# A change to a kernel

A Trainium2 kernel in raw Bass. Each change is traced through the code before it is run; then its result is given, and at the end why.

## The inputs

From the reference program:

~~~python
D_MODEL = 1024
BATCH = 1
SEQ = 256
DEPTH = 1
CHUNK = 64
N_HEADS_A = 4
HEAD_DIM_A = 64
WIDTH_A = N_HEADS_A * 2 * HEAD_DIM_A
Q_BLOCK = 128
N_HEADS_B = 8
HEAD_DIM_B = 64
WIDTH_B = N_HEADS_B * HEAD_DIM_B
N_PREV_CHUNKS = 8
REL_CLIP = 128
IN_COLS = 3 * WIDTH_A + 3 * WIDTH_B + 2 * D_MODEL
N_EXPERTS = 32
TOP_K = 4
D_FF = 1024
SWIGLU_ALPHA = 1.702
SWIGLU_LIMIT = 7.0
EXPERT_BLOCK = 128
DEEPNORM_ALPHA = (2 * DEPTH) ** 0.25
DEEPNORM_BETA = (8 * DEPTH) ** -0.25
LN_EPS = 1e-5
DEPTH_2 = 2
CONV_DIM = D_MODEL // 2
CONV_WIDTH = 3
HG_HEADS = 4
HG_DK = 128
HG_DV = (D_MODEL // 2) // HG_HEADS
HG_FDIM = HG_HEADS * HG_DK
HG_WIDTH = HG_HEADS * HG_DV
SB_HEADS = 16
SB_HEAD_DIM = D_MODEL // SB_HEADS
SB_WIDTH = SB_HEADS * SB_HEAD_DIM
D_FF_2 = 4 * D_MODEL
N_EVEN = (DEPTH_2 + 1) // 2
N_ODD = DEPTH_2 // 2
AB_IN = 3 * CONV_DIM + 2 * HG_FDIM + 2 * HG_WIDTH
AB_MIX = CONV_DIM + HG_WIDTH
EPS = 1e-6
_drawn_inputs = setup_inputs
def setup_inputs(seed=0):
    out = dict(first_inputs(seed))
    for name, value in second_inputs(seed + 1).items():
        if name != "x":
            out[name + "_2"] = value
    return out
def setup_inputs(seed=0):
    import zlib
    import numpy as np
    out = dict(_drawn_inputs(seed))
    spreads = {}
    factors = {'b_gate': 8.0,
     'lambda_q1': 24.707,
     'lambda_k1': 3.845,
     'lambda_q2': 4.682,
     'lambda_k2': 6.963,
     'subln_w': 5.234,
     'rel_bias': 8.0,
     'w_branch_b': 2.9,
     'b_router': 8.0,
     'b_exp_in': 8.0,
     'b_exp_out': 8.0,
     'norm_mix_2': 4.687,
     'norm_mlp_2': 23.16,
     'hg_norm_2': 64.0,
     'lb_logits_2': 7.597,
     'q_norm_2': 200.0,
     'k_norm_2': 200.0,
     'w_qkv_2': 8.0,
     'w_out_c_2': 8.0}
    for name, (base, spread) in spreads.items():
        noise = np.random.default_rng([zlib.crc32(name.encode()), seed]).standard_normal(out[name].shape)
        drawn = base * np.exp(spread * noise) if base else spread * noise
        out[name] = __import__('jax').numpy.asarray(drawn.astype(out[name].dtype))
    for name, factor in factors.items():
        out[name] = (out[name] * factor).astype(out[name].dtype)
    return out
~~~

## The kernel

This version passes the check below. Parts that the changes do not touch are left out, as marked.

~~~python
import math
from contextlib import ExitStack
import concourse.bass as bass
import concourse.mybir as mybir
F32 = mybir.dt.float32
F32R = mybir.dt.float32r
I32 = mybir.dt.int32
ALU = mybir.AluOpType
ACT = mybir.ActivationFunctionType
AX = mybir.AxisListType.X
ds = bass.ds
P = 128
D = 1024
S = 256
TT = S // P
KT = D // P
COLS = 512
CK = 4
# ... lines 19 to 32 left out
E = 32
TOPK = 4
CAP = 64
# ... lines 36 to 44 left out
    def sem(self, name):
        return self.ctx.enter_context(self.nc.semaphore(name))
# ... lines 47 to 57 left out
def make_experts(c):
# ... lines 59 to 61 left out
    c.choice = c.sb("choice", [P, TT, 2, CAP], ctx=c.moe)
# ... lines 63 to 65 left out
    c.acts = c.sb("acts", [P, KT, CAP], ctx=c.moe)
# ... lines 67 to 73 left out
    whole = c.raw[:, :, :, :].rearrange("p (s r) k n -> p s (r k n)", r=2)
# ... lines 75 to 83 left out
def make(nc, ctx, dram):
# ... lines 85 to 95 left out
    c.rs = c.sb("rs", [P, TT])
    c.spill = c.sb("spill", [1, PASSES * E + 1], I32)
    c.psum = ctx.enter_context(nc.psum_tensor("banks", [P, 8, COLS], F32))
    c.bank = [c.psum[:, b, :] for b in range(8)]
# ... lines 100 to 114 left out
    c.mod_stored = c.sem("mod_stored")
# ... lines 116 to 122 left out
def load_chunk(c, sp, n, slot, src, whole=False):
# ... lines 124 to 138 left out
def split_low_half(c, dve, n, h, done):
    rows = slice(h * CK // 2, (h + 1) * CK // 2)
    dve.wait_ge(c.high_ready, n + 1)
    dve.tensor_tensor(c.wl[:, n % RING, rows], c.raw[:, n % RING, rows], c.wh[:, n % RING, rows].bitcast(F32),
                      ALU.subtract).then_inc(done, 1)
def multiply_by_tiles(c, pe, n, k0, first_banks, last_banks, xh=None, xl=None):
    xh, xl = xh or c.xth, xl or c.xtl
    for m in range(TT):
        toks = slice(m * P, m * P + P)
        for chunk, banks in ((n, first_banks), (n + 1, last_banks)):
            pe.wait_ge(c.low_ready, chunk + 1)
            for k in range(CK):
                for j, (x, w) in enumerate(((xh, c.wh), (xh, c.wl), (xl, c.wh))):
                    mm = pe.matmul(banks[m][:, :], x[:, k0 + k, toks], w[:, chunk % RING, k], start=False,
                                   stop=k == CK - 1 and j == 2, skip_group_check=True)
            mm.then_inc(c.tile_used if m == 0 else c.used, 1)
def multiply_rows(c, pe, n, slot, k0, banks, first, last, xh=None, xl=None, long=False, turn=None,
# ... lines 156 to 158 left out
    for k in ks:
        if turn is not None and k % 2 == 0:
            pe.wait_ge(c.xl_ready, turn + (k0 + k) // 2 + 1)
        for m in range(len(banks)):
            toks = slice(m * P, m * P + P)
            for j, (x, w) in enumerate(((xh, c.wh), (xh, c.wl), (xl, c.wh))):
                mm = pe.matmul(banks[m][:, :], x[:, k0 + k, toks], w[:, slot, k],
                               start=first and k == 0 and j == 0, stop=last and k == CK - 1 and j == 2,
                               skip_group_check=long)
    if ks[-1] == CK - 1:
        mm.then_inc(c.used, 1)
def multiply_tile(c, pe, n, slot, k0, bank, m, first, done=None, last=True, turn=None):
    pe.wait_ge(c.low_ready, n + 1)
    toks = slice(m * P, m * P + P)
    for k in range(CK):
        if turn is not None and k % 2 == 0:
            pe.wait_ge(c.xl_ready, turn + FOR_ROWS.index((m, (k0 + k) // 2)) + 1)
        for j, (x, w) in enumerate(((c.xth, c.wh), (c.xth, c.wl), (c.xtl, c.wh))):
            mm = pe.matmul(bank[:, :], x[:, k0 + k, toks], w[:, slot, k], start=first and k == 0 and j == 0,
                           stop=last and k == CK - 1 and j == 2, skip_group_check=True)
    if done is not None:
        mm.then_inc(done, 1)
def multiply_cols(c, pe, n, slot, k0, banks, first, last, xh=None, xl=None, turn=None, ready=(1, 2, 3, 4), half=None):
    xh, xl = xh or c.xth, xl or c.xtl
    pe.wait_ge(half or c.low_ready, 1 if half else n + 1)
    for k in range(CK):
# ... lines 185 to 188 left out
        for b in range(COLS // P):
            out = banks[b // 2][:, (b % 2) * S:(b % 2) * S + S]
            cols = slice(b * P, b * P + P)
            for j, (w, x) in enumerate(((c.wh, xh), (c.wh, xl), (c.wl, xh))):
                mm = pe.matmul(out, w[:, slot, k, cols], x[:, k0 + k, :],
                               start=first and k == 0 and j == 0 and b % 2 == 0,
                               stop=last and k == CK - 1 and j == 2, skip_group_check=True)
    mm.then_inc(c.used, 1)
# ... lines 197 to 200 left out
def root_act(c, act, v):
    act.wait_ge(c.rv_ready, v + 1)
    act.activation(c.rs[:, :], c.rv[:, :], ACT.Sqrt).then_inc(c.rs_ready, 1)
def ready_roots_act(c, act):
    act.activation(c.rs[:, :], c.rs[:, :], ACT.Sqrt)
def layer_norm_dve(c, dve, v, x, gain, shift):
# ... lines 207 to 219 left out
    for m in range(TT):
        last = dve.scalar_tensor_tensor(x[:, m], x[:, m], c.rs[:, m:m + 1], shift, ALU.mult, ALU.add)
# ... lines 222 to 241 left out
def turn_dve(c, dve, v, banks, kt=KT, at=0):
    for b in range(kt // 2):
        dve.wait_ge(c.xh_ready, v + b + 1)
        part = slice(at + 2 * b, at + 2 * b + 2)
# ... lines 246 to 250 left out
PANELS = 6 * D // COLS
GIVEN = 8
GIVEN_IN = (0, 0, 0, 0, 1, 1, 2, 1, 2, 1)
class ModPart:
    def __init__(self, c, layer, first, count, bank, rows, sums, name):
        self.layer, self.first, self.count, self.bank = layer, first, count, bank
        self.chunks = PANEL * count
        self.W = c.chunk
        c.parts += 1
        self.stored = 16 * c.parts
        self.number = c.parts
        self.sums = sums
        self.rows = rows
# ... lines 264 to 271 left out
GROUP = 32
# ... lines 273 to 278 left out
def keep_busy(c, pe, bank, count):
    for _ in range(count):
        pe.matmul(bank[:, 0:P], c.ident[:, :], c.ident[:, :], start=True, stop=True, skip_group_check=True)
def mod_product(c, pe, part, j, rows):
    p, h = j // PANEL, j % PANEL
    for k in range(CK):
        mm = pe.matmul(c.bank[part.bank][k * GROUP:k * GROUP + GROUP, :],
                       c.silu[:, h * CK + k, PANELS - 1 - p:PANELS - 1 - p + GROUP],
                       rows[:, k], start=j == part.given and (k > 0 or part.given == 0),
                       stop=j == part.chunks - 1, skip_group_check=True)
    return mm
# ... lines 290 to 299 left out
def mod_bias_load(c, act, part):
    lo = part.first * COLS
    act.dma_start(part.rows, c.dram["ada_b_2"][part.layer, lo:lo + part.count * COLS].rearrange(
        "(j n) -> j n", n=COLS)).then_inc(part.loaded, 16)
def mod_bias_dve(c, dve, part):
    dve.wait_ge(c.folded, part.number)
    dve.wait_ge(part.loaded, 16)
    dve.tensor_tensor(part.rows, c.bank[part.bank][0:part.count, :], part.rows, ALU.add).then_inc(part.done, 1)
def mod_turn_pe(c, pe, part, n):
    pe.wait_ge(part.done, 1)
    for b in range(COLS // P):
        t = pe.transpose(c.bank[part.bank][:, b * part.count:(b + 1) * part.count], part.rows[:, b * P:b * P + P],
                         c.ident[0:part.count, 0:part.count])
    t.then_inc(c.mod_turned, 1)
def mod_keep_dve(c, dve, part, n):
    dve.wait_ge(c.mod_turned, n + 1)
    blocks = COLS // P
    cols = c.mod_cols[:, part.layer, part.first * blocks:(part.first + part.count) * blocks]
    dve.tensor_copy(cols.rearrange("p (j b) -> p b j", b=blocks),
                    c.bank[part.bank][:, 0:blocks * part.count].rearrange("p (b j) -> p b j", b=blocks)
                    ).then_inc(c.mod_kept, 1)
def mod_store_act(c, act, part):
    act.wait_ge(part.done, 1)
    row = part.layer * PANELS + part.first
    act.dma_start(c.mod_rows[row:row + part.count, :], part.rows).then_inc(c.mod_stored, 16)
# ... lines 325 to 329 left out
def phase_in(c):
# ... lines 331 to 333 left out
    after = panels * 2
# ... lines 335 to 370 left out
    with ExitStack() as local, nc.Block() as block:
# ... lines 372 to 471 left out
        def _(act):
# ... lines 473 to 496 left out
            for p in range(6, panels - 1):
                act.wait_ge(evacuated, p + 1)
                cols = slice((p - 6) * COLS, (p - 5) * COLS)
                act.activation(c.gates[:, :, cols], c.gates[:, :, cols], ACT.Sigmoid)
        @block.vector
        def _(dve):
# ... lines 503 to 515 left out
            for m in range(TT):
                dve.tensor_scalar(c.x[:, m], c.x[:, m], c.mv[:, m, 0:1], c.rs[:, m:m + 1], ALU.subtract, ALU.mult
                                  ).then_inc(normed, 1)
            split_low(c, dve, W, 0)
            for b in range(KT // 2):
# ... lines 521 to 523 left out
                part = slice(2 * b, 2 * b + 2)
# ... lines 525 to 550 left out
            for p in range(panels):
# ... lines 552 to 580 left out
                for b in range(2):
# ... lines 582 to 588 left out
                    else:
                        g = slice((p - 6) * COLS, (p - 5) * COLS)
# ... lines 591 to 629 left out
def phase_attend(c):
# ... lines 631 to 647 left out
    with ExitStack() as local:
# ... lines 649 to 658 left out
        norm = c.qka[:, :, :, :].rearrange("p j h s -> p j (h s)")
        part = c.first_part = ModPart(c, 0, 0, FIRST_MOD, 7, c.acts[0:FIRST_MOD, :, :].rearrange("p k s -> p (k s)"), a[:, 0].rearrange("p j s -> p (j s)"), "mod0a_")
        part.early = part.given = GIVEN
        W, after = part.W, part.chunks - GIVEN
        @block.sync
        def _(sp):
# ... lines 665 to 676 left out
            for j, name in enumerate(("ln1_g", "ln1_b")):
                sp.dma_start(norm[:, j, :], d[name][0].partition_broadcast(P)).then_inc(c.ln_loaded, 16)
        @block.tensor
        def _(pe):
            def scores(u):
# ... lines 682 to 685 left out
                for j in range(2):
                    half = slice(j * 64, j * 64 + 64)
                    out = c.bank[2 * (u % 2) + j][:, 0:S]
                    mm = pe.matmul(out, qk[half, 0, h, m * P:m * P + P], qk[half, 1, h, :],
                                   start=True, stop=True)
                mm.then_inc(scored, 1)
# ... lines 692 to 700 left out
            def mix(u):
# ... lines 702 to 705 left out
                for j in range(1 if u < diff else 2):
                    for k in range(TT):
                        wt = at[:, u % 2, (2 * j + k) * P:(2 * j + k) * P + P]
                        if u < diff:
                            mm = pe.matmul(c.bank[6][:, 0:P], wt, c.va[:, k, h * P:h * P + P],
                                           start=k == 0, stop=k == 1)
                        else:
                            v0 = (2 * h + j) * 64
                            mm = pe.matmul(c.bank[6][:, j * 64:j * 64 + 64], wt, c.vb[:, k, v0:v0 + 64],
                                           start=k == 0, stop=k == 1)
                mm.then_inc(mixed, 1)
            scores(0)
            pe.wait_ge(c.silu_step, 2)
            for u in range(units + 2):
# ... lines 720 to 722 left out
                if u >= units:
                    keep_busy(c, pe, c.bank[0], 6 if u == units else 2)
# ... lines 725 to 730 left out
            keep_busy(c, pe, c.bank[2], 5)
# ... lines 732 to 739 left out
        def _(act):
            act.wait_ge(c.gates_ready, 1)
            cols = slice(2 * D - COLS, 2 * D)
            act.activation(c.gates[:, :, cols], c.gates[:, :, cols], ACT.Sigmoid).then_inc(c.gated, 1)
# ... lines 744 to 857 left out
def phase_merge(c):
    nc, d = c.nc, c.dram
    W = c.chunk
    after = 8
    w_out = d["w_out"][0]
    st, it = c.moe_ring, c.items
    bias_loaded = c.sem("moe_bias_loaded")
# ... lines 865 to 870 stand in the diff
    logits_kept = c.sem("logits_kept")
    top_step = c.sem("top_step")
    routed = c.routed = c.sem("routed")
    ranked = c.sem("ranked")
    c.logits_done = logits_done
# ... lines 876 to 878 left out
    first = c.first_part
    with ExitStack() as local:
        mg = c.o
        gb = c.at
        norm = c.qka[:, :, :, :].rearrange("p j h s -> p j (h s)")
# ... lines 884 to 887 left out
        before = c.sb("before", [P, P], ctx=local)
# ... lines 889 to 901 left out
        def _(sp):
            for n in range(LOADED, after):
                load_chunk(c, sp, W + n, n % RING, rows_cols(w_out, 512, n % 2 * COLS))
            sp.wait_ge(c.mod_stored, first.stored)
# ... lines 906 to 929 left out
        def _(act):
            for n in range(AHEAD, 4):
                split_high(c, act, W + n, (W + n) // RING + 1, n % RING)
            act.dma_start(wr[:, :, :], d["w_router"][0].rearrange("(k p) e -> p k e", p=P)).then_inc(ln_loaded, 16)
# ... lines 934 to 939 stand in the diff
            act.dma_start(bias_rows, d["b_exp_in"][0].rearrange("e (j f) -> (e j) f", f=CK * P)
                          ).then_inc(bias_loaded, 16)
            for n in range(4 + AHEAD, after):
                split_high(c, act, W + n, (W + n) // RING + 1, n % RING)
            def keep_turned(m):
                for g in range(2):
                    act.wait_ge(c.turned, 12 + 2 * m + g + 1)
                    act.copy(ht[:, g * CK:g * CK + CK, m * P:m * P + P],
                             c.bank[turned_banks[m] + g].rearrange("p (k s) -> p k s", k=CK)).then_inc(c.xh_ready, 1)
            root_tile_act(c, act, 1, 0)
            keep_turned(0)
            root_tile_act(c, act, 2, 1)
            act.wait_ge(bias_turned, 1)
            act.copy(c.bias_in[:, :].rearrange("p (x r) -> p x r", r=CK),
                     c.bank[0].rearrange("p (r x) -> p x r", r=CK))
            keep_turned(1)
# ... lines 956 to 958 left out
        def _(dve):
            def gated(out, m, bank, cols, ins=()):
                return dve.tensor_tensor(out, bank, c.gates[:, m, cols], ALU.mult)
            parts = mg[:, :, COLS:D], gb
            for p in range(2):
# ... lines 964 to 967 left out
                for m in range(TT):
                    last = gated(parts[p][:, m], m, c.bank[2 + 2 * p + m][:, :], slice(D + p * COLS, D + p * COLS + COLS))
                linked(c, dve, last)
                if p == 0:
                    mod_keep_dve(c, dve, first, 0)
            split_low(c, dve, W + 4, 4 % RING)
            dve.wait_ge(c.used, W + 3)
            for m in range(TT):
                linked(c, dve, gated(mg[:, m, 0:COLS], m, c.bank[m][:, :], slice(0, COLS)))
                dve.tensor_tensor(mg[:, m, 0:COLS], mg[:, m, 0:COLS], mg[:, m, COLS:D], ALU.add).then_inc(merged, 1)
            dve.wait_ge(merged, 2)
            for m in range(TT):
# ... lines 980 to 984 left out
                linked(c, dve, gated(mg[:, m, COLS:D], m, c.bank[6 + m][:, :], slice(COLS, D)))
# ... lines 986 to 990 left out
            def residual(m, h):
                cols = slice(h * COLS, h * COLS + COLS)
                linked(c, dve, dve.scalar_tensor_tensor(c.x[:, m, cols], c.x[:, m, cols], RES,
                                                        c.bank[(4, 0)[h] + m][:, :], ALU.mult, ALU.add))
                return dve.bn_stats(c.stats[:, m, h, :], c.x[:, m, cols])
            def stats(m):
                linked(c, dve, dve.bn_aggr(c.mv[:, m, :], c.stats[:, m].rearrange("p a b -> p (a b)")))
                linked(c, dve, dve.tensor_scalar(c.rv[:, m:m + 1], c.mv[:, m, 1:2], EPS_LN, None, ALU.add))
                dve.reciprocal(c.rv[:, m:m + 1], c.rv[:, m:m + 1]).then_inc(c.rv_ready, 1)
            def normed(m):
# ... lines 1001 to 1008 stand in the diff
                dve.wait_ge(logits_kept, m + 1)
                linked(c, dve, dve.max(top[:, m, :], lg[:, m, :]))
                linked(c, dve, dve.max_index(index[:, m, :], top[:, m, :], lg[:, m, :]))
# ... lines 1012 to 1070 left out
        def _(pe):
# ... lines 1072 to 1082 left out
            multiply_rows(c, pe, W + 5, 5 % RING, CK, c.bank[0:2], True, False, long=True)
            turned_all(c, pe, 10, 4)
            for m in range(TT):
                for p in range(2):
# ... lines 1087 to 1094 stand in the diff
                        t.then_inc(c.turned, 1)
            def logits(m):
                for k in range(KT):
                    if k % CK == 0:
                        pe.wait_ge(c.xh_ready, 12 + 2 * m + k // CK + 1)
                    mm = pe.matmul(c.bank[4][:, m * E:m * E + E], ht[:, k, m * P:m * P + P], wr[:, k, :],
                                   start=k == 0, stop=k == KT - 1)
                mm.then_inc(logits_done, 1)
            turn_tile(0)
            pe.wait_ge(ln_loaded, 64)
            keep_busy(c, pe, c.bank[3], 5)
            logits(0)
            pe.wait_ge(bias_loaded, 16)
            for r in range(CK):
# ... lines 1109 to 1115 stand in the diff
            pe.wait_ge(tri_step, 3)
            pe.matmul(c.bank[5][:, 0:E], before[:, :], c.pick[:, 0], start=True, stop=True)
            pe.matmul(c.bank[5][:, E:2 * E], ones[:, :], c.pick[:, 0], start=True, stop=False)
            keep_busy(c, pe, c.bank[1], 9)
# ... lines 1120 to 1126 stand in the diff
        c.totals_pe = totals_pe
ITEM = 6
FIRST = 4
SECONDS = 2
FRONT = 2
HALF = 64
# ... lines 1133 to 1139 left out
class Items:
    def __init__(self, c):
        def sem(signal):
            return c.sem("item_" + signal)
        self.chosen = sem("chosen")
        self.gathered = sem("gathered")
# ... lines 1146 to 1159 left out
def hid_banks(c, par):
    return 4 + 2 * par
def choose(c, dve, it, items):
    for a, item in enumerate(items):
        for m in range(TT):
            x = dve.tensor_scalar(c.choice[:, m, a, :], c.slot_number[:, 0:CAP], c.place_of[:, m, ds(item, 1)], None,
                                  ALU.is_equal)
    x.then_inc(it.chosen, 1)
def weigh_dve(c, dve, it, item, expert):
    for m in range(TT):
# ... lines 1170 to 1188 stand in the diff
    act.copy(c.xs[:, 0:CK, 0:wide], c.bank[hid_banks(c, par)][:, 0:CK * wide].rearrange("p (k s) -> p k s", k=CK)
             ).then_inc(it.low_rows, 1)
def keep_high_dve(c, dve, it, n, par, count):
    wide = count * CAP
    dve.wait_ge(it.gathered, n * 2 + 2)
    dve.tensor_copy(c.xs[:, CK:KT, 0:wide],
                    c.bank[hid_banks(c, par) + 1][:, 0:CK * wide].rearrange("p (k s) -> p k s", k=CK)
# ... lines 1196 to 1199 left out
def turn_back_pe(c, pe, it, seq, par):
    pe.wait_ge(it.weighed, seq + 1)
    for m in range(TT):
        t = pe.transpose(c.bank[hid_banks(c, par) + 1][:, m * P:m * P + P], c.weighed[:, m, :], c.ident[:, :])
    t.then_inc(it.back_turned, 1)
def keep_back_act(c, act, it, seq, par):
    act.wait_ge(it.back_turned, seq + 1)
    act.wait_ge(it.combined, seq + 1)
    act.copy(c.back[:, :], c.bank[hid_banks(c, par) + 1][:, 0:S]).then_inc(it.back_kept, 1)
def first_layer_pe(c, st, pe, k, slot, laps, par, own):
    pe.wait_ge(st.arrived[slot], laps)
    for r in range(2):
        for pn in range(2):
            for half in range(2):
                at = r * 2 * FF + half * FF + pn * COLS
                mm = pe.matmul(c.bank[hid_banks(c, par) + pn][half * HALF:half * HALF + HALF, :],
                               c.xs[:, 2 * k + r, own * CAP:own * CAP + CAP], st.slots[slot][:, at:at + COLS], start=k == 0 and r == 0,
                               stop=k == FIRST - 1 and r == 1, skip_group_check=True)
    mm.then_inc(st.used, 1)
def second_layer_pe(c, st, pe, j, slot, laps, par, halves=None):
    pe.wait_ge(st.arrived[slot], laps)
    for r in range(4):
        if halves is not None and r == 2:
            pe.wait_ge(halves, 16 * (E * ITEM // EXPERT_SLOTS + 1))
        for half in range(2):
            at = r * D + half * COLS
            mm = pe.matmul(c.bank[hid_banks(c, par)][half * HALF:half * HALF + HALF, :], c.acts[:, 4 * j + r, :],
                           st.slots[slot][:, at:at + COLS], start=j == 0 and r == 0, stop=j == SECONDS - 1 and r == 3,
                           skip_group_check=True)
    mm.then_inc(st.used, 1)
def turn_hidden_pe(c, pe, it, seq, par):
    pe.wait_ge(it.gate_kept, seq + 1)
    pe.wait_ge(it.up_kept, seq + 1)
    for q in range(KT):
        pn, at = q // CK, q % CK
        t = pe.transpose(c.bank[hid_banks(c, par) + pn][:, q % CK * P:q % CK * P + P],
                         c.hid[:, pn, at::CK], c.ident[:, :])
    t.then_inc(it.turned, 1)
def combine_pe(c, pe, it, seq, par, tile_done=None):
    pe.wait_ge(it.y_kept, seq + 1)
    pe.wait_ge(it.back_kept, seq + 1)
    for m in range(TT):
        if m and tile_done is not None:
            mm.then_inc(tile_done, 1)
        for half in range(2):
            rows = slice(half * HALF, half * HALF + HALF)
            mm = pe.matmul(c.bank[2 * m + half], c.back[rows, m * P:m * P + P], c.y[rows, :],
                           start=False, stop=False, skip_group_check=True)
    mm.then_inc(it.combined, 1)
def keep_gate_act(c, st, act, it, seq, par, used):
    act.wait_ge(st.used, used)
    act.wait_ge(it.turned, seq + 1)
    act.copy(c.hid[:, 0, :], c.bank[hid_banks(c, par)]).then_inc(it.gate_kept, 1)
def keep_up_dve(c, st, dve, it, seq, par, used):
    dve.wait_ge(st.used, used)
    dve.wait_ge(it.turned, seq + 1)
    dve.tensor_copy(c.hid[:, 1, :], c.bank[hid_banks(c, par) + 1]).then_inc(it.up_kept, 1)
def sigmoid_act(c, act, it, seq):
    act.wait_ge(it.glu_ready, seq + 1)
    act.activation(c.sig[:, :, :], c.gate_half[:, :, :], ACT.Sigmoid, scale=1.702).then_inc(it.sig_ready, 1)
def keep_y_act(c, st, act, it, seq, par, used):
    act.wait_ge(st.used, used)
    act.wait_ge(it.combined, seq + 1)
    act.copy(c.y[:, :], c.bank[hid_banks(c, par)]).then_inc(it.y_kept, 1)
def swiglu_dve(c, st, dve, it, seq, par, expert, free):
    steps, per = 0, 4
# ... lines 1266 to 1270 left out
    b0 = hid_banks(c, par)
# ... lines 1272 to 1275 left out
    step(dve.tensor_tensor(c.gate_half[:, :, :], turned[:, :, 0:CAP], bias(0), ALU.add))
    dve.tensor_scalar(c.gate_half[:, :, :], c.gate_half[:, :, :], 7.0, None, ALU.min).then_inc(it.glu_ready, 1)
# ... lines 1278 to 1280 left out
    step(dve.scalar_tensor_tensor(c.up_half[:, :, :], c.up_half[:, :, :], 1.0, c.gate_half[:, :, :],
# ... lines 1282 to 1284 left out
    dve.tensor_tensor(c.acts[:, :, :], c.up_half[:, :, :], c.sig[:, :, :], ALU.mult).then_inc(it.hidden, 1)
# ... lines 1286 to 1298 left out
    turn = [(layer, 2 - layer, which) for layer, which in order_of(True)]
    return ([(1, 0, k) for k in range(FIRST)] + turn)[:EXPERT_SLOTS]
def phase_experts(c):
    nc, d = c.nc, c.dram
# ... lines 1303 to 1309 stand in the diff
    c.hid = c.sb("hid", [P, 2, COLS], ctx=c.exp)
    c.y = c.sb("y", [P, COLS], ctx=c.exp)
    c.weighed = c.sb("weighed", [P, TT, SLOTS], ctx=c.exp)
    c.gate_half = c.sb("gate_half", [P, 8, CAP], ctx=c.exp)
# ... lines 1314 to 1324 left out
    def turns(eng, body, first=0, end=E // CYCLE):
        with eng.Fori(first, end) as i:
# ... lines 1327 to 1334 left out
    block = c.block
    c.any_spill = {}
    c.tile_summed = c.sem("tile_summed")
    c.last_half = st.arrived[(E * ITEM) % EXPERT_SLOTS]
# ... lines 1339 to 1345 stand in the diff
        def _(sp):
            def turn(seq, lap, u, more, later):
                for j, (layer, which) in enumerate(order_of(more, later)):
                    if isinstance(seq, int) and used(seq, j) <= EXPERT_SLOTS:
# ... lines 1350 to 1353 left out
                    rows = (first_rows if layer == 1 else second_rows)(w, which)
                    if isinstance(seq, int) and seq == last and j == SECONDS - 1:
                        sp.dma_start(st.slots[slot(u, j)][:, 0:2 * D], rows[:, 0:2 * D]
                                     ).then_inc(st.arrived[slot(u, j)], 16)
                        sp.wait_ge(st.used, E * ITEM - EXPERT_SLOTS + 1)
                        sp.dma_start(st.slots[slot(u, j)][:, 2 * D:4 * D], rows[:, 2 * D:4 * D]
                                     ).then_inc(c.last_half, 16)
                    else:
                        sp.dma_start(st.slots[slot(u, j)], rows).then_inc(st.arrived[slot(u, j)], 16)
# ... lines 1363 to 1368 left out
                    turn(i * CYCLE + u, i, u, True, True)
            for u in range(E % CYCLE):
                seq = E // CYCLE * CYCLE + u
                turn(seq, E // CYCLE, u, seq + 1 < E, seq + 2 < E)
# ... lines 1373 to 1381 stand in the diff
            act.copy(weight_t, c.bank[7][:, 0:P]).then_inc(weight_kept, 1)
            def turn(seq, lap, u, more, later):
                par = u % 2
                keep_gate_act(c, st, act, it, seq, par, seq * ITEM + FIRST)
# ... lines 1386 to 1400 left out
        def _(dve):
# ... lines 1402 to 1407 left out
            def turn(seq, lap, u, more, later):
# ... lines 1409 to 1416 left out
                if not par and later:
                    dve.wait_ge(it.gathered, pair(lap, u) * 2 + 2)
# ... lines 1419 to 1426 left out
        @block.tensor
        def _(pe):
            for started in (it.turned, it.combined):
                pe.sem_inc(started, 1)
# ... lines 1431 to 1436 stand in the diff
                if k == FIRST - 1:
                    pe.wait_ge(c.routed, WEIGHTED)
                    for m, h, rows in groups:
                        t = pe.matmul(c.bank[7][rows, 0:P], c.weight[:, m, :], c.ident[:, :], start=True, stop=True)
# ... lines 1441 to 1444 left out
            pe.wait_ge(moe_loaded, 16 * len(groups))
            pe.wait_ge(weight_kept, 1)
            for m, h, rows in groups:
                pe.matmul(c.bank[2 * m + h], weight_t[rows], bias_out[rows], start=True, stop=False,
# ... lines 1449 to 1454 left out
            def turn(seq, lap, u, more, later):
                par = u % 2
                if par and more:
                    gather_pe(c, pe, it, pair(lap, u + 1), 1 - par, 2)
# ... lines 1459 to 1493 left out
def spill_bodies(c):
# ... lines 1495 to 1497 left out
    it = c.items
    def items(eng, name, body):
        count = eng.alloc_register("spill_seq_" + name)
        eng.reg_mov(count, E)
        with eng.If(c.any_spill[name]):
            with eng.Fori(1, PASSES) as b:
                with eng.Fori(0, E) as e:
                    flag = eng.value_load(c.spill[0:1, ds(b * E + e, 1)], min_val=0, max_val=1)
                    with eng.If(flag):
                        seq = eng.snap(count, min_val=E, max_val=E + S * TOPK // CAP - 1)
                        body(seq, b * E + e, e)
                        eng.reg_add(count, count, 1)
# ... lines 1510 to 1541 left out
    def spill_dve(dve):
        def body(seq, item, e):
            dve.wait_ge(it.gathered, gathers(seq) * 2)
# ... lines 1545 to 1551 left out
    def spill_pe(pe):
        pe.sem_inc(st.used, SPILL_SLOTS)
        def body(seq, item, e):
            gather_pe(c, pe, it, gathers(seq), 0, 1)
# ... lines 1556 to 1580 left out
def make_second(c):
# ... lines 1582 to 1591 left out
    c.h_ready = c.sem("h2_ready")
    c.tile_used = c.sem("tile_used")
    c.tiles = 0
# ... lines 1595 to 1601 left out
def norm_apply_dve(c, dve, v, m, source, gain, shift):
# ... lines 1603 to 1605 left out
    dve.scalar_tensor_tensor(c.x[:, m], c.x[:, m], c.rs[:, m:m + 1], shift, ALU.mult, ALU.add).then_inc(c.x_ready, 1)
def root_tile_act(c, act, v, m):
    act.wait_ge(c.rv_ready, v + 1)
    act.activation(c.rs[:, m:m + 1], c.rv[:, m:m + 1], ACT.Sqrt).then_inc(c.rs_ready, 1)
# ... lines 1610 to 1616 left out
def diag_tile_dve(c, dve, v, m):
    dve.wait_ge(c.rs_ready, v + 1)
    dve.tensor_scalar(c.diag[:, m, :], c.ident[:, :], c.rs[:, m:m + 1], None, ALU.mult).then_inc(c.h_ready, 1)
# ... lines 1620 to 1627 left out
def static_source(c, n):
    k = n - c.second
    for name, count in SECOND:
        if k < count:
# ... lines 1632 to 1644 left out
        k -= count
def taken_whole(c, n):
    k = n - c.second
    for name, count in SECOND:
        if k < count:
            return k >= 0 and name in ("mod1b", "mod1c")
        k -= count
# ... lines 1652 to 1656 left out
def load_static(c, sp, first, end):
    for n in range(c.chunk + first, c.chunk + end):
# ... lines 1659 to 1661 left out
def make_recur(c):
# ... lines 1663 to 1673 left out
    c.kk = [c.sb("kk0", [P, HG, S], ctx=cm), c.sb("kk1", [P, HG, S], ctx=cm)]
# ... lines 1675 to 1722 left out
def scale_dve(c, dve, l):
# ... lines 1724 to 1729 left out
    dve.tensor_tensor(halves(c.kk[l % 2][:, :, :], w)[:, :, 0], halves(c.key[:, :, :], w)[:, :, 0],
                      halves(c.dd[l % 2], w)[:, :, 0], ALU.mult).then_inc(c.scaled, 1)
def phase_project_ab(c):
    nc, d = c.nc, c.dram
    W = c.chunk
    ring = c.moe_ring
# ... lines 1736 to 1770 left out
    part = c.scan_part = ModPart(c, 1, 0, SCAN_MOD, 7, mod_rows[:, :], c.kk[1][:, 0:2].rearrange("p h s -> p (h s)"),
# ... lines 1772 to 1780 left out
    if True:
        @block.sync
        def _(sp):
# ... lines 1784 to 1796 left out
            sp.wait_ge(c.mod_stored, c.first_part.stored)
# ... lines 1798 to 1800 left out
        def _(pool):
# ... lines 1802 to 1822 left out
            for t in c.kk:
# ... lines 1824 to 1829 left out
        def _(act):
# ... lines 1831 to 1845 left out
            modulate_pairs_act(c, act, entry, slice(0, 1))
            root_tile_act(c, act, FIRST_RMS + 1, 1)
            modulate_pairs_act(c, act, entry, slice(1, 6))
            high(c, act, W + 1)
            modulate_pairs_act(c, act, entry, slice(6, KT))
# ... lines 1851 to 1878 left out
        def _(dve):
# ... lines 1880 to 1890 left out
            dve.scalar_tensor_tensor(c.x[:, 1], c.x[:, 1], c.rs[:, 1:2], c.ln2[:, 1, :], ALU.mult, ALU.add
# ... lines 1892 to 1899 left out
            halve_pairs_dve(c, dve, entry, slice(0, 3))
            split_low_half(c, dve, W, 1, c.low_ready)
            halve_pairs_dve(c, dve, entry, slice(3, 6))
            low(c, dve, W + 1)
            halve_pairs_dve(c, dve, entry, slice(6, KT))
            for p in range(panels):
# ... lines 1906 to 1926 left out
                for b in range(2):
                    bank = panel_banks(p)[b]
                    wide = bank.rearrange("p (k s) -> p k s", k=2)
                    tiles = slice(2 * b, 2 * b + 2)
                    if p == 1:
                        last = dve.tensor_copy(c.ac[:, tiles, :], wide)
                    elif p == 2:
                        last = dve.tensor_tensor(c.ac[:, tiles, :], wide, c.ac[:, tiles, :], ALU.mult)
                    elif kinds[p] == "T":
                        last = dve.tensor_copy(outs[p][:, tiles, :], wide)
# ... lines 1937 to 1955 left out
        def _(pe):
# ... lines 1957 to 1959 left out
            keep_busy(c, pe, c.bank[4], 9)
            spill_pe(pe)
            keep_busy(c, pe, c.bank[4], 12)
# ... lines 1963 to 1976 left out
def phase_recur(c):
# ... lines 1978 to 1986 left out
    with ExitStack() as local:
        qq, kk, key = c.qq, c.kk, c.key
        kk0, kk1 = kk
# ... lines 1990 to 1992 left out
        def _(sp):
            load_static(c, sp, RING, part.chunks - BEFORE + 4 + LOADED)
            sp.wait_ge(c.mod_stored, part.stored)
# ... lines 1996 to 2027 left out
        def _(dve):
# ... lines 2029 to 2066 left out
            for m in range(TT):
                for h in range(HG):
                    head = slice(h * P, h * P + P)
# ... lines 2070 to 2089 left out
        def _(pe):
            def pairs(l):
                q, k = (c.q, key) if l == 0 else (qq[l % 2], kk[l % 2])
# ... lines 2093 to 2096 left out
                for m in range(TT if l < levels - 1 else 1):
                    for h in range(HG):
                        m2 = m if l < levels - 1 else 1
                        mm = pe.matmul(c.bank[2 * (l % 2) + m][:, h * P:h * P + P], k[:, h, m * P:m * P + P],
                                       q[:, h, m2 * P:m2 * P + P], start=True, stop=True)
                mm.then_inc(c.paired, 1)
            def sums(l):
                pe.wait_ge(masked, l + 1)
                for m in range(TT if l < levels - 1 else 1):
                    for h in range(HG):
                        m2 = m if l < levels - 1 else 1
                        mm = pe.matmul(c.bank[4 + m2][:, h * P:h * P + P],
# ... lines 2109 to 2111 left out
                mm.then_inc(summed, 1)
# ... lines 2113 to 2129 left out
def gate_add_dve(c, dve, m, h, bank, gate):
    cols = slice(h * COLS, h * COLS + COLS)
    linked(c, dve, dve.tensor_tensor(c.h[:, m, cols], bank, gate[:, cols], ALU.mult))
    dve.tensor_tensor(c.x[:, m, cols], c.x[:, m, cols], c.h[:, m, cols], ALU.add).then_inc(c.x_ready, 1)
def add_early_tile_dve(c, dve, banks, gate):
    for h in range(2):
        c.tiles += 1
        dve.wait_ge(c.tile_used, c.tiles)
# ... lines 2138 to 2150 left out
        self.turn, self.order, self.lead, self.banks = turn, order, lead, banks
        self.layer, self.j = layer, j
def scale_turn_tile_pe(c, pe, entry, ready, m, behind=None):
    pe.wait_ge(c.h_ready, ready + m + 1)
# ... lines 2155 to 2169 left out
def halve_pairs_dve(c, dve, entry, places):
    for m, b in entry.order[places]:
        dve.wait_ge(c.xh_ready, entry.turn + entry.order.index((m, b)) + 1)
        part, toks = slice(2 * b, 2 * b + 2), slice(m * P, m * P + P)
# ... lines 2174 to 2176 left out
def add_tiles_dve(c, dve, site, used, banks, gate, entry):
# ... lines 2178 to 2187 left out
    halve_pairs_dve(c, dve, entry, slice(0, entry.lead))
    factor_dve(c, dve, site, 1)
    diag_tile_dve(c, dve, v + 1, 1)
    halve_pairs_dve(c, dve, entry, slice(entry.lead, KT))
def square_half_act(c, act, site, junk, m, h):
    cols = slice(h * COLS, h * COLS + COLS)
    act.wait_ge(c.x_ready, SEEN + SEEN_EACH * site + 2 * m + h + 1)
    act.activation(junk[:, m, cols], c.x[:, m, cols], ACT.Square, accum_out=c.half_ss[:, h, m:m + 1]
                   ).then_inc(c.squared, 1)
def norm_act(c, act, site, junk, entry):
# ... lines 2198 to 2202 left out
    modulate_pairs_act(c, act, entry, slice(0, entry.lead))
    square_half_act(c, act, site, junk, 1, 1)
    root_tile_act(c, act, v + 1, 1)
    modulate_pairs_act(c, act, entry, slice(entry.lead, KT))
# ... lines 2207 to 2215 left out
def late_chunk_dve(c, dve, j):
# ... lines 2217 to 2220 left out
    for k in range(CK):
        scale, rows, total = c.silu[:, h * CK + k, PANELS - 1:PANELS], c.late_in[:, j % 2, k], c.late_sums[p]
        if h == 0 and k == 0:
            x = dve.tensor_scalar(total, rows, scale, None, ALU.mult)
        else:
            if k == 0:
                dve.wait_ge(c.given_taken, GIVEN + j)
            x = dve.scalar_tensor_tensor(total, rows, scale, total, ALU.mult, ALU.add)
# ... lines 2229 to 2237 left out
def late_select_pe(c, pe, part):
# ... lines 2239 to 2241 left out
    for p in range(panels):
        g = p % CK
        mm = pe.matmul(c.bank[7][g * GROUP:g * GROUP + GROUP, :],
                       c.selector[:, STICK_MOD - 1 - p:STICK_MOD - 1 - p + GROUP], c.late_sums[p],
                       start=p < CK, stop=LATE == part.chunks and p >= panels - CK, skip_group_check=True)
    mm.then_inc(c.given_added, 1)
# ... lines 2248 to 2252 left out
def phase_mlp(c, layer):
# ... lines 2254 to 2260 left out
    with ExitStack() as local:
# ... lines 2262 to 2324 left out
        def _(dve):
            dve.sem_inc(c.act_ready, 2) if layer == 0 else None
            def quarter(i, more):
# ... lines 2328 to 2330 left out
                for p in range(2):
# ... lines 2332 to 2341 left out
                    part = slice(CK * p, CK * p + CK)
# ... lines 2343 to 2365 left out
        def _(pe):
            for m in range(TT):
                scale_turn_tile_pe(c, pe, entry, TT + 2 * TT * layer, m)
            def quarter(i, first, last):
                for p in range(2):
                    pe.wait_ge(c.relu_ready, i * 2 + (done + p + 1))
                    for h in range(2):
                        j = 2 * p + h
                        multiply_cols(c, pe, i * QUARTER + (W + j), (W + j) % RING, h * CK,
                                      c.bank[4 + 2 * p:6 + 2 * p], h == 0, h == 1,
                                      turn=entry.turn if first and p == 0 else None, ready=BOTH_TILES)
                for h in range(2):
                    pe.wait_ge(c.act_ready, i * 2 + (done + h + 3))
                    for p in range(2):
                        j = 4 + 2 * h + p
                        if not (last and h == 1):
                            multiply_rows(c, pe, i * QUARTER + (W + j), (W + j) % RING, h * CK,
                                          (c.bank[p], c.bank[2 + p]), first and h == 0, False, ah, al, True)
# ... lines 2384 to 2392 left out
SD = D // SB
def phase_qkv(c):
# ... lines 2395 to 2411 left out
    with ExitStack() as local:
# ... lines 2413 to 2418 left out
        def split_with(p):
            first = 2 * p + 2 + (p == 2)
            return list(range(first, 2 * p + 4 + (p == 1)))
# ... lines 2422 to 2453 left out
        def _(dve):
            for p in range(panels):
# ... lines 2456 to 2464 left out
                cols = slice(p % 2 * COLS, p % 2 * COLS + COLS)
                out = c.v16 if p >= 4 else tokens[:, p // 2]
                dve.tensor_copy(out[:, :, cols], c.psum[:, p % 2 * 2:p % 2 * 2 + 2, :]).then_inc(evacuated, 1)
# ... lines 2468 to 2513 left out
def phase_stick(c):
# ... lines 2515 to 2531 left out
    with ExitStack() as local:
# ... lines 2533 to 2545 left out
        def _(sp):
            load_static(c, sp, RING - 2, part.chunks - LATE + 2 + LOADED)
            sp.wait_ge(c.mod_stored, part.stored)
# ... lines 2549 to 2554 left out
        def _(pe):
            def scores(u):
# ... lines 2557 to 2559 left out
                for j in range(2):
                    half = slice(j * 64, j * 64 + 64)
                    mm = pe.matmul(c.bank[2 * m + j][:, 0:w], c.qt[half, u // 2, m * P:m * P + P],
                                   c.kt[half, u // 2, 0:w], start=True, stop=True)
                mm.then_inc(scored, 1)
# ... lines 2565 to 2573 left out
            def mix(u):
# ... lines 2575 to 2578 left out
                if u < units - 2:
                    keep_busy(c, pe, c.bank[6 + u % 2], 1)
                pe.wait_ge(keyed, ATTENDED + u + 1)
                for k in range(u % 2 + 1):
                    for j in range(2):
                        v0 = (u // 2 * 2 + j) * SD
                        mm = pe.matmul(mixture(u)[j * SD:j * SD + SD], c.v16[:, k, v0:v0 + SD],
                                       at[:, u % 2, (2 * j + k) * P:(2 * j + k) * P + P],
                                       start=k == 0, stop=k == u % 2, skip_group_check=True)
                mm.then_inc(mixed, 1)
# ... lines 2589 to 2622 left out
        def _(act):
# ... lines 2624 to 2658 left out
            act.wait_ge(c.mod_stored, part.stored)
# ... lines 2660 to 2666 left out
        def _(dve):
# ... lines 2668 to 2684 left out
            for u in range(units):
# ... lines 2686 to 2689 left out
                if u == 1:
                    dve.wait_ge(c.folded, part.number)
                    dve.wait_ge(part.loaded, 16)
                    dve.tensor_tensor(part.rows, c.bank[7][0:part.count, :], part.rows, ALU.add).then_inc(part.done, 1)
# ... lines 2694 to 2706 left out
def phase_store(c, out):
    stored = c.sem("stored")
    @c.block.sync
    def _(sp):
        seen = SEEN + 3 * SEEN_EACH
        for m in range(TT):
            for h in range(2):
                cols = slice(h * COLS, h * COLS + COLS)
                sp.wait_ge(c.x_ready, seen + 2 * m + h + 1)
                sp.dma_start(out[0, m * P:m * P + P, cols], c.x[:, m, cols]).then_inc(stored, 16)
        sp.wait_ge(stored, 2 * 16 * TT)
# ... lines 2718 to 2748 left out
NAMES = ["x", "ln_in_g", "ln_in_b", "w_in", "b_gate", "lambda_q1", "lambda_k1", "lambda_q2", "lambda_k2",
         "subln_w", "rel_bias", "w_branch_a", "w_branch_b", "w_out", "ln1_g", "ln1_b", "w_router", "b_router",
         "w_exp_in", "b_exp_in", "w_exp_out", "b_exp_out", "ln2_g", "ln2_b", "c_2", "ada_w_2", "ada_b_2",
# ... lines 2752 to 2763 left out
~~~

## The check

Each version is built for the chip and then run in the instruction-level simulator with its race detector on. The run must end, and the outputs must be finite and agree with the reference within bounds. A version can fail by a data race, a semaphore race, a deadlock, NaN or inf, wrong values, a read of memory that it has not written, or a refusal by the build. The simulator fills memory that was never written with NaN and refuses most reads of bytes that still belong to an earlier tile.

## Change 1, to the kernel above

~~~diff
--- before.py
+++ after.py
@@ -865,6 +865,7 @@
     bias_turned = c.sem("moe_bias_turned")
     ln_loaded = c.ln_loaded
     merged = c.sem("merged")
+    c.moe_loaded = c.sem("moe_loaded")
     added = c.sem("added")
     h_ready = c.sem("h_ready")
     logits_done = c.sem("logits_done")
@@ -934,6 +935,13 @@
             act.dma_start(br[:, :], d["b_router"][0].partition_broadcast(P)).then_inc(ln_loaded, 16)
             split_high(c, act, W + 4, (W + 4) // RING + 1, 4 % RING)
             turn_act(c, act, 8, c.bank[2:4], 4, 4)
+            act.wait_ge(c.mod_stored, first.stored)
+            output_bias = c.acts[:, :, :].rearrange("p k s -> p (k s)")
+            for m in range(TT):
+                for h in range(2):
+                    rows = slice((2 * m + h) * E, (2 * m + h) * E + E)
+                    act.dma_start(output_bias[rows], d["b_exp_out"][0][:, h * COLS:h * COLS + COLS]
+                                  ).then_inc(c.moe_loaded, 16)
             for n in range(4 + 1, 4 + AHEAD):
                 split_high(c, act, W + n, (W + n) // RING + 1, n % RING)
             turn_act(c, act, 10, c.bank[6:8], 4, 0)
@@ -1001,8 +1009,10 @@
                 linked(c, dve, dve.scalar_tensor_tensor(c.x[:, m], c.x[:, m], c.mv[:, m, 0:1], norm[:, 0, :],
                                                         ALU.subtract, ALU.mult))
                 dve.wait_ge(c.rs_ready, 2 + m)
-                dve.scalar_tensor_tensor(c.x[:, m], c.x[:, m], c.rs[:, m:m + 1], norm[:, 1, :], ALU.mult, ALU.add
-                                         ).then_inc(h_ready, 1)
+                for h in range(2):
+                    cols = slice(h * COLS, h * COLS + COLS)
+                    dve.scalar_tensor_tensor(c.x[:, m, cols], c.x[:, m, cols], c.rs[:, m:m + 1], norm[:, 1, cols],
+                                             ALU.mult, ALU.add).then_inc(h_ready, 1)
             def route(m):
                 dve.wait_ge(logits_done, m + 1)
                 dve.tensor_tensor(lg[:, m], c.bank[4][:, m * E:m * E + E], br[:, :], ALU.add).then_inc(logits_kept, 1)
@@ -1087,8 +1097,11 @@
                     multiply_tile(c, pe, W + 6 + p, (6 + p) % RING, 0, c.bank[4 - 4 * p + m], m, False,
                                   c.used if m else half_used)
             def turn_tile(m):
-                pe.wait_ge(h_ready, m + 1)
                 for k in range(KT):
+                    if k % CK == 0:
+                        if m and k:
+                            keep_busy(c, pe, c.bank[1], 1)
+                        pe.wait_ge(h_ready, 2 * m + k // CK + 1)
                     t = pe.transpose(c.bank[turned_banks[m] + k // CK][:, k % CK * P:k % CK * P + P],
                                      c.x[:, m, k * P:k * P + P], c.ident[:, :])
                     if k % CK == CK - 1:
@@ -1109,7 +1122,6 @@
                 t = pe.transpose(c.bank[0][:, r * P:r * P + P], bias_rows[:, r::CK], c.ident[:, :])
             t.then_inc(bias_turned, 1)
             turn_tile(1)
-            keep_busy(c, pe, c.bank[1], 3)
             pe.wait_ge(logits_kept, 1)
             logits(1)
             pe.wait_ge(routed, 1)
@@ -1120,7 +1132,7 @@
             pe.wait_ge(routed, TT)
             pe.matmul(c.bank[5][:, E:2 * E], before[:, :], c.pick[:, 1], start=False, stop=True).then_inc(ranked, 1)
             keep_busy(c, pe, c.bank[1], 3)
-            gather_pe(c, pe, it, 0, 1, 2)
+            gather_pe(c, pe, it, 0, 1, 2, range(CK + 2))
         def totals_pe(pe):
             pe.matmul(c.bank[6][:, 0:E], ones[:, :], c.pick[:, 0], start=True, stop=False)
             pe.matmul(c.bank[6][:, 0:E], ones[:, :], c.pick[:, 1], start=False, stop=True).then_inc(ranked, 1)
@@ -1170,19 +1182,18 @@
         x = dve.tensor_scalar(c.weighed[:, m, :], c.slot_number[:, :], c.place_of[:, m, ds(item, 1)],
                               c.weight[:, m, ds(expert, 1)], ALU.is_equal, ALU.mult)
     x.then_inc(it.weighed, 1)
-def gather_pe(c, pe, it, n, par, count):
+def gather_pe(c, pe, it, n, par, count, tiles=range(KT)):
     pe.wait_ge(it.chosen, n + 1)
     wide = count * CAP
-    for g in range(2):
-        bank = c.bank[hid_banks(c, par) + g]
-        for k in range(CK):
-            kk = g * CK + k
-            rows = slice(kk // 2 * 2 * P + kk % 2, kk // 2 * 2 * P + kk % 2 + 2 * P - 1, 2)
-            for m in range(TT):
-                mm = pe.matmul(bank[:, k * wide:k * wide + wide], c.x[:, m, rows],
-                               c.choice[:, m, 0:count, :].rearrange("p a s -> p (a s)"),
-                               start=m == 0, stop=m == TT - 1)
-        mm.then_inc(it.gathered, 1)
+    for kk in tiles:
+        bank, k = c.bank[hid_banks(c, par) + kk // CK], kk % CK
+        rows = slice(kk // 2 * 2 * P + kk % 2, kk // 2 * 2 * P + kk % 2 + 2 * P - 1, 2)
+        for m in range(TT):
+            mm = pe.matmul(bank[:, k * wide:k * wide + wide], c.x[:, m, rows],
+                           c.choice[:, m, 0:count, :].rearrange("p a s -> p (a s)"),
+                           start=m == 0, stop=m == TT - 1)
+        if k == CK - 1:
+            mm.then_inc(it.gathered, 1)
 def keep_low_act(c, act, it, n, par, count):
     wide = count * CAP
     act.wait_ge(it.gathered, n * 2 + 1)
@@ -1303,7 +1314,7 @@
     W = c.chunk
     w1, w2 = d["w_exp_in"][0], d["w_exp_out"][0]
     st, it = c.moe_ring, c.items
-    moe_loaded = c.sem("moe_loaded")
+    moe_loaded = c.moe_loaded
     weight_turned = c.sem("weight_turned")
     weight_kept = c.sem("weight_kept")
     c.xs = c.sb("xs", [P, KT, 2 * CAP], ctx=c.exp)
@@ -1339,7 +1350,7 @@
     def load_spill(eng, name):
         c.any_spill[name] = eng.value_load(c.spill[0:1, PASSES * E:PASSES * E + 1], min_val=0, max_val=1)
     with ExitStack() as local:
-        bias_out = c.gate_half[:, :, :].rearrange("p a s -> p (a s)")
+        bias_out = c.acts[:, :, :].rearrange("p k s -> p (k s)")
         weight_t = c.y[:, 0:P]
         groups = [(m, h, slice((2 * m + h) * E, (2 * m + h) * E + E)) for m in range(TT) for h in range(2)]
         @block.sync
@@ -1373,9 +1384,6 @@
         @block.scalar
         def _(act):
             keep_low_act(c, act, it, 0, 1, 2)
-            act.wait_ge(c.logits_done, TT)
-            for m, h, rows in groups:
-                act.dma_start(bias_out[rows], d["b_exp_out"][0][:, h * COLS:h * COLS + COLS]).then_inc(moe_loaded, 16)
             act.wait_ge(c.routed, SPILL_KNOWN)
             load_spill(act, "act")
             act.wait_ge(weight_turned, 1)
@@ -1431,6 +1439,8 @@
             for k in range(FIRST):
                 if k == 0:
                     pe.wait_ge(it.low_rows, 1)
+                if k == 1:
+                    gather_pe(c, pe, it, 0, 1, 2, range(CK + 2, KT))
                 if k == 2:
                     pe.wait_ge(it.high_rows, 1)
                     c.totals_pe(pe)
~~~

### Trace

1. The diff, in order.
- `c.moe_loaded` is now created in `phase_merge`.
- ACT in merge, after `turn_act(c, act, 8, ...)`, waits `mod_stored >= first.stored` and issues four DMAs of 32 rows x 512 into `c.acts`.
- `normed` writes `c.x[:, m]` in two 512-column halves, with one `h_ready` increment each.
- `turn_tile` waits `h_ready` per half and runs one `keep_busy` on bank 1 at m=1, k=4.
- Three `keep_busy` calls after `turn_tile(1)` go.
- The first gather covers tiles 0..5, and `gather_pe` takes a tile range.
- `moe_loaded` in experts becomes the shared semaphore, and `bias_out` views `c.acts` instead of `gate_half`.
- ACT in experts loses `wait_ge(c.logits_done, TT)` and the four DMAs.
- PE gathers tiles 6 and 7 before the k=1 first-layer step.

2. `c.moe_loaded`: four DMAs add 16 each, so the total is 64. PE waits `16 * len(groups)` = 64, which only the full set reaches. One name replaces the other, so no semaphore is added.

3. Shape of the new destination. `c.acts` is `[P, KT, CAP]` = 8*64 = 512 columns, and the view is `[128, 512]`. Rows (2m+h)*32 give 0, 32, 64, 96, each 32 long, so all 128 partitions and 512 columns are written before `pe.matmul(c.bank[2 * m + h], weight_t[rows], bias_out[rows], ...)` reads them. Writer and reader use the same view and row formula.

4. Who else holds `c.acts` when ACT writes? `first_part.rows` is `c.acts[0:FIRST_MOD]`. Its printed readers are `mod_store_act` (a DMA) and the transposes of `mod_turn_pe`; its writers are the bias load and `mod_bias_dve`.
- The store: `self.stored = 16 * c.parts`, and the new wait demands that total. The Trainium skill's DMA page says only the full 16 per DMA means all engines have finished, so the read is over. The store itself waits `part.done`, which follows `mod_bias_dve`, which waits `part.loaded`.
- The transposes: does anything order them before the new DMA? DVE runs `mod_keep_dve(c, dve, first, 0)` at p == 0, waiting `mod_turned`. Only later does DVE produce the merged halves (`merged`, then the gating from banks 6 and 7). The transposes that raise `turned` past 8 read that merged result, and `turn_act(8)` sits before the new DMA on ACT. The chain is `mod_turned` -> DVE -> merged data -> PE -> `turned` -> ACT. The PE lines 1072 to 1082 and the body of `turn_act` are left out, but the data flow requires these edges.

5. Could the ACT wait hang? `mod_store_act` must be issued on ACT before it. The merge ACT body is printed from its start to `keep_turned(1)` with no store in it; lines 956 to 958 are left out, as is most of the attend ACT body. SP in merge waits the same `first.stored` right after its chunk loads, which suits a store issued in attend. The printed lines show no cycle; this stays a small uncertainty.

6. Is `c.acts` an alias of another merge buffer such as `bias_rows` (also 128 x 512)? Lines 884 to 901 are left out. The `bias_rows` DMA had no `mod_stored` wait before it on ACT, which it would have needed to sit in `c.acts`. Nothing printed puts it there.

7. The end of life of the bias in `c.acts`. PE reads it before the turns of the experts. The next writer is `swiglu_dve`, whose final step writes `c.acts` from values built on the transposed hidden rows. PE issues `turn_hidden_pe` for seq 0 after the bias matmuls, and the skill's PSUM page has matmuls complete in program order. The write comes after the read.

8. Removed `logits_done` wait on ACT. It guarded the DMA into `gate_half`, which is gone. `keep_low_act` stood before that wait already; the `weight_t` copy waits `weight_turned`, which PE reaches much later. `gate_half` is now first written by DVE in swiglu, after `turned`. Nothing is left unguarded.

9. `h_ready` counts. m=0 gives 1, 2 and m=1 gives 3, 4. `turn_tile` waits `2 * m + k // CK + 1`: m=0, k=0 waits 1; k=4 waits 2; m=1 waits 3 and 4. Tiles 0..3 read columns 0..511 and tiles 4..7 read 512..1023, matching the halves. `norm[:, 1, cols]` is `[P, 512]`, like its operands. The two halves write disjoint columns. No other printed wait uses this semaphore.

10. Bank 1 at m=1, k=4. `residual(1, 1)` reads bank 0+1 = 1 on DVE. The `keep_busy` comes after PE passed `h_ready >= 3`, and DVE raises that in `normed(1)`, whose statistics depend on that residual. Is bank 1 a `turned_banks` member? Earlier code wrote bank 1 straight after `turn_tile(1)` with no wait on ACT's copies, which would have destroyed a turned tile. So bank 1 is free.

11. The split gather. Part one, kk 0..5: bank 6 gets kk 0..3 and `gathered` becomes 1 at k=3; bank 7 gets kk 4, 5 at columns 0..255 with no increment. Part two, kk 6, 7: columns 256..511 of bank 7, and kk=7 gives `gathered` = 2. Each column group runs start at m=0 and stop at m=1 back to back, so a later start, which clears bits and not data, hurts no open group. With the default range the increments fall at kk 3 and 7 as before.

12. Cycle check. k=0 needs `low_rows`, from `keep_low_act` at `gathered >= 1`: met by part one. k=0 and k=1 read `c.xs[:, 0..3]`, the low half. k=2 waits `high_rows`, from DVE at `gathered >= 2`: met by part two, issued before k=1. `totals_pe`, which DVE's `ranked` needs, still stands after that wait at k=2. No circle.

13. Overwrites between the two parts. k=0 writes banks 4 and 5, not 7; weight transposes into bank 7 come at k=3, after `high_rows`. `choose` for a later pair is preceded by `wait_ge(it.gathered, pair * 2 + 2)`, which for pair 0 is 2, the end of part two. ACT reads bank 6 while PE writes bank 7: different banks.

14. Weighing. The riskiest new access is the early DMA into `c.acts`, closed for the store by `act.wait_ge(c.mod_stored, first.stored)` and for the transposes by the `mod_keep_dve` chain. The left-out position of the store and the aliases in 884 to 901 remain as modest risk. The forecast is that it passes.

Verdict before the run: it passes the check (chance of passing: 85 in 100).

### Result

The version passed the check. It also gave the right result on a Trainium2 chip.

## Why change 1 passed

A near version failed with a data race:

~~~text
RaceCondition: Single-core race (core 0)
WRITE(acts) without proper synchronization with prior op READ(acts) that updates mod_stored to 16, but this WRITE only waited on mod_stored >= 0. Both are SDMA packets (numbered per (queue, engine) ring, over the whole run, in the order their producers registered them): prior is packets on HWDGE queue of Activation (qActDynamicHW) engines 0,1,2,3,4,5,6,7,8,9,10,11 (#8 on engine 0); current is packets on HWDGE queue of Activation (qActDynamicHW) engines 0,1,2,3,4,5,6,7,8,9,10,11,12,13,14,15 (#12 on engine 0): the two DMAs spray these bytes over their engines differently (or the simulator does n [cut]
[cut]
~~~

From that version to this one:

~~~diff
--- before.py
+++ after.py
@@ -936,4 +936,11 @@
             split_high(c, act, W + 4, (W + 4) // RING + 1, 4 % RING)
             turn_act(c, act, 8, c.bank[2:4], 4, 4)
+            act.wait_ge(c.mod_stored, first.stored)
+            output_bias = c.acts[:, :, :].rearrange("p k s -> p (k s)")
+            for m in range(TT):
+                for h in range(2):
+                    rows = slice((2 * m + h) * E, (2 * m + h) * E + E)
+                    act.dma_start(output_bias[rows], d["b_exp_out"][0][:, h * COLS:h * COLS + COLS]
+                                  ).then_inc(c.moe_loaded, 16)
             for n in range(4 + 1, 4 + AHEAD):
                 split_high(c, act, W + n, (W + n) // RING + 1, n % RING)
@@ -948,10 +955,4 @@
                     act.copy(ht[:, g * CK:g * CK + CK, m * P:m * P + P],
                              c.bank[turned_banks[m] + g].rearrange("p (k s) -> p k s", k=CK)).then_inc(c.xh_ready, 1)
-            output_bias = c.acts[:, :, :].rearrange("p k s -> p (k s)")
-            for m in range(TT):
-                for h in range(2):
-                    rows = slice((2 * m + h) * E, (2 * m + h) * E + E)
-                    act.dma_start(output_bias[rows], d["b_exp_out"][0][:, h * COLS:h * COLS + COLS]
-                                  ).then_inc(c.moe_loaded, 16)
             root_tile_act(c, act, 1, 0)
             keep_turned(0)
~~~

The easiest place to break is the early refill of `c.acts`. `first_part.rows` is `c.acts[0:FIRST_MOD]`, and `mod_store_act` reads those rows by DMA to `c.mod_rows`. The new DMAs overwrite the same bytes with the expert output bias.

The line that keeps it right is `act.wait_ge(c.mod_stored, first.stored)`, just above the loop. `self.stored` is `16 * c.parts`, and the message shows the store raising `mod_stored` to 16. After the wait, the store's read is over.

The near version issued the same four DMAs later, with no such line. Its message names the pair: a READ(acts) that takes `mod_stored` to 16, and a WRITE(acts) that "only waited on mod_stored >= 0". Both ran on the Activation HWDGE queue, the read on engines 0 to 11 and the write on 0 to 15. The later issue did not order them. This version moves the DMAs even earlier and is clean because of the wait.

The rule comes from the Trainium skill's DMA page: DMAs on one queue are not ordered by issue across the engines over which their packets are spread, and only the full completion count tells that a DMA is done. The message agrees.

The transposes that read the rows are likely ordered through `mod_turned`, DVE and `turned`; part of that chain is left out. Whether the near version would misbehave on a chip: not run.

The trace in hindsight. Step 4 decided it, by the wait on `first.stored`.

Step 1 is false in "Three `keep_busy` calls": the diff removes one call, `keep_busy(c, pe, c.bank[1], 3)`, with a count of 3. Step 4's list, "Its printed readers are `mod_store_act` (a DMA) and the transposes", omits `mod_bias_dve`, which also reads `part.rows`; its `part.done` precedes the store.

Step 4's `turned` chain, step 5 on where the store is issued, step 6 on `bias_rows`, step 10 on `turned_banks` and step 13 on `pair` rested on left-out lines or inference. The result settles step 5's doubt, since the run ended. It also settles that no alias in the omitted lines raced in the simulator; the near message confirms that the store was the real hazard.

To carry over. When a DMA is moved to refill a buffer that an earlier DMA reads, check that the issuing engine waits for that earlier DMA's full completion count; sharing one HWDGE queue does not order the two where their packets for the same bytes run on different engines.
